# GLA output matmuls: block-diagonal queries replaced by one 64-row matmul per head, with the output banks, head schedule and stores regrouped by head

A Trainium2 kernel in raw Bass, reviewed for correctness before it was run.

## The reference

~~~python
import jax, jax.numpy as jnp
from jax import lax
import numpy as np
D_MODEL = 1024
BATCH = 1
SEQ = 4096
DEPTH = 1
CHUNK = 64
PLE_DIM = 256
GLA_HEADS = 4
GLA_DK = 64
GLA_DV = 128
GLA_WIDTH = GLA_HEADS * GLA_DV
GLA_QK = GLA_HEADS * GLA_DK
GATE_RANK = 16
GATE_TAU = 16.0
CONV_WIDTH = 512
CONV_K = 3
D_MIX = GLA_WIDTH + CONV_WIDTH
SPLITS = [GLA_QK, GLA_QK, GLA_WIDTH, GLA_WIDTH, GATE_RANK,
          CONV_WIDTH, CONV_WIDTH, CONV_WIDTH, CONV_WIDTH]
D_IN = int(sum(SPLITS))
EPS = 1e-6
kernel_name = "hybrid_gla_shortconv_block"
def _rmsnorm(x, w):
    xf = x.astype(jnp.float32)
    y = xf * lax.rsqrt(jnp.mean(xf * xf, axis=-1, keepdims=True) + EPS)
    return (y * w.astype(jnp.float32)).astype(x.dtype)
def _gla_chunked(q, k, v, log_a):
    b, s, h, dk = q.shape
    dv = v.shape[-1]
    nc = s // CHUNK
    qc = q.reshape(b, nc, CHUNK, h, dk).astype(jnp.float32)
    kc = k.reshape(b, nc, CHUNK, h, dk).astype(jnp.float32)
    vc = v.reshape(b, nc, CHUNK, h, dv).astype(jnp.float32)
    cum = jnp.cumsum(log_a.reshape(b, nc, CHUNK, h, dk).astype(jnp.float32), axis=2)
    cum_end = cum[:, :, -1:]
    k_dec = kc * jnp.exp(cum_end - cum)
    gamma = jnp.exp(cum_end[:, :, 0])
    d_state = jnp.einsum('bnchk,bnchv->bnhkv', k_dec, vc)
    def step(state, inp):
        g, ds = inp
        state = g[..., None] * state + ds
        return state, state
    init = jnp.zeros((b, h, dk, dv), jnp.float32)
    _, states = lax.scan(step, init, (jnp.moveaxis(gamma, 1, 0), jnp.moveaxis(d_state, 1, 0)))
    states = jnp.moveaxis(states, 0, 1)
    o = jnp.einsum('bnchk,bnhkv->bnchv', qc, states)
    return o.reshape(b, s, h, dv).astype(q.dtype)
def _causal_depthwise_conv(u, w, bias):
    up = jnp.pad(u, ((0, 0), (CONV_K - 1, 0), (0, 0)))
    s = u.shape[1]
    out = bias
    for j in range(CONV_K):
        out = out + w[j] * up[:, j:j + s]
    return out
def setup_inputs(seed: int = 0) -> dict:
    key = jax.random.key(seed)
    ks = jax.random.split(key, 16)
    f32 = jnp.float32
    x = jax.random.normal(ks[0], (BATCH, SEQ, D_MODEL), f32)
    p = jax.random.normal(ks[1], (DEPTH, BATCH, SEQ, PLE_DIM), f32)
    norm_w = 1.0 + 0.02 * jax.random.normal(ks[2], (DEPTH, D_MODEL), f32)
    w_in = jax.random.normal(ks[3], (DEPTH, D_MODEL, D_IN), f32) * D_MODEL ** -0.5
    w_alpha_up = jax.random.normal(ks[4], (DEPTH, GATE_RANK, GLA_QK), f32) * GATE_RANK ** -0.5
    b_alpha = 0.5 + 0.1 * jax.random.normal(ks[5], (DEPTH, GLA_QK), f32)
    gla_norm_w = 1.0 + 0.02 * jax.random.normal(ks[6], (DEPTH, GLA_DV), f32)
    conv_w = jax.random.normal(ks[7], (DEPTH, CONV_K, CONV_WIDTH), f32) * CONV_K ** -0.5
    conv_b = 0.02 * jax.random.normal(ks[8], (DEPTH, CONV_WIDTH), f32)
    w_out = jax.random.normal(ks[9], (DEPTH, D_MIX, D_MODEL), f32) * D_MIX ** -0.5
    w_ple = jax.random.normal(ks[10], (DEPTH, PLE_DIM, D_MODEL), f32) * PLE_DIM ** -0.5
    w_ple_gate = jax.random.normal(ks[11], (DEPTH, D_MODEL, D_MODEL), f32) * D_MODEL ** -0.5
    b_ple_gate = 0.02 * jax.random.normal(ks[12], (DEPTH, D_MODEL), f32)
    final_norm_w = 1.0 + 0.02 * jax.random.normal(ks[13], (D_MODEL,), f32)
    return {"x": x, "p": p, "norm_w": norm_w, "w_in": w_in, "w_alpha_up": w_alpha_up,
            "b_alpha": b_alpha, "gla_norm_w": gla_norm_w, "conv_w": conv_w, "conv_b": conv_b,
            "w_out": w_out, "w_ple": w_ple, "w_ple_gate": w_ple_gate, "b_ple_gate": b_ple_gate,
            "final_norm_w": final_norm_w}
def reference(x, p, norm_w, w_in, w_alpha_up, b_alpha, gla_norm_w, conv_w, conv_b,
              w_out, w_ple, w_ple_gate, b_ple_gate, final_norm_w):
    b, s, _ = x.shape
    idx = list(np.cumsum(SPLITS)[:-1])
    h = x
    for i in range(DEPTH):
        n = _rmsnorm(h, norm_w[i])
        z = n @ w_in[i]
        q, k, v, g_gla, a_low, cb, cc, cu, g_conv = jnp.split(z, idx, axis=-1)
        log_a = jax.nn.log_sigmoid((a_low @ w_alpha_up[i] + b_alpha[i]).astype(jnp.float32)) / GATE_TAU
        qh = q.reshape(b, s, GLA_HEADS, GLA_DK) * (GLA_DK ** -0.5)
        kh = k.reshape(b, s, GLA_HEADS, GLA_DK)
        vh = v.reshape(b, s, GLA_HEADS, GLA_DV)
        o_gla = _gla_chunked(qh, kh, vh, log_a.reshape(b, s, GLA_HEADS, GLA_DK))
        o_gla = _rmsnorm(o_gla, gla_norm_w[i]).reshape(b, s, GLA_WIDTH)
        y_gla = o_gla * jax.nn.silu(g_gla)
        y_conv = cb * _causal_depthwise_conv(cc * cu, conv_w[i], conv_b[i])
        y_conv = y_conv * jax.nn.silu(g_conv)
        h = h + jnp.concatenate([y_gla, y_conv], axis=-1) @ w_out[i]
        gate = jax.nn.sigmoid(h @ w_ple_gate[i] + b_ple_gate[i])
        h = h + gate * (p[i] @ w_ple[i])
    return _rmsnorm(h, final_norm_w)
_drawn_inputs = setup_inputs
def setup_inputs(seed=0):
    import zlib
    import numpy as np
    out = dict(_drawn_inputs(seed))
    spreads = {}
    factors = {'norm_w': 2.899,
     'b_alpha': 3.218,
     'gla_norm_w': 178.832,
     'conv_b': 67.267,
     'b_ple_gate': 200.0,
     'final_norm_w': 20.592,
     'w_ple_gate': 30.256,
     'p': 7.363,
     'w_ple': 7.373}
    for name, (base, spread) in spreads.items():
        noise = np.random.default_rng([zlib.crc32(name.encode()), seed]).standard_normal(out[name].shape)
        drawn = base * np.exp(spread * noise) if base else spread * noise
        out[name] = __import__('jax').numpy.asarray(drawn.astype(out[name].dtype))
    for name, factor in factors.items():
        out[name] = (out[name] * factor).astype(out[name].dtype)
    return out
~~~

## The kernel before

This version passed the check below.

Parts that the change does not touch are left out, as marked.

~~~python
from contextlib import ExitStack
import concourse.bass as bass
from concourse import mybir
P = 128
D_MODEL, SEQ = 1024, 4096
TB = 512
NB = SEQ // TB
KT = D_MODEL // P
HEADS, DK, DV = 4, 64, 128
QK, RANK, CHUNK = HEADS * DK, 16, 64
KA = QK + RANK
TT = TB // P
NCH = TB // CHUNK
PLE_K = 2
UP = 96
EPS = 1e-6
FIRST_AHEAD = 2
AHEAD_OF_MEAN, AHEAD_OF_KEYS = 22, 9
V_BY_DVE = 4
KA_BY_DVE = (0, 2)
HALF_A, HALF_B = slice(0, TB // 2), slice(TB // 2, TB)
BIG = D_MODEL * 4
ROW = TB * 4
F32 = mybir.dt.float32
F32R = mybir.dt.float32r
ACT = mybir.ActivationFunctionType
ALU = mybir.AluOpType
GLA = 0
LOG_EXP = "natural_log_exp_and_others"
V_NORM, V_GLA, V_CW, V_CB, V_BG, V_FIN = 0, 8, 9, 21, 25, 33
N_VEC = 41
W_KA, W_V, W_Q, W_G, N_W = 0, 4, 8, 10, 14
# ... lines 33 to 35 left out
NP = NB // 2
STEPS = 3 * NP
CONV_STEPS = 2 * NP
Q11, Q12, Q21, Q22 = range(4)
OPERAND = (Q11, Q11, Q12, Q21, Q11, Q22, Q21)
A_BANK = (2, 0, 1, 5)
C_BANK = (6, 3, 4, 7)
CC, CU, GC, CB = range(4)
ALL_STEPS = STEPS + NP
RING = 3
RES = 5
RESULT = ((0, 0), (1, 1), (1, 0), (0, 1))
PRODUCT = (P2, P5, P3, P4)
UNITS = tuple([(0, q) for q in range(4)] + [(1, 0), (1, 1), (2, 0), (2, 1), (1, 2), (1, 3), (2, 2), (2, 3)]
              + [(3, q) for q in range(4)])
FIRST_SQUARE = (0, 4)
ADDED = tuple(u for u in range(16) if u not in FIRST_SQUARE)
C_RING = (6, 3)
PLE_RING = (4, 7)
MAIN = (0, 1, 2)
O_BANK = (3, 4)
DS_BANK = (5, 6)
FIRST_ROOT = (3, 4)
SMALL = 7
H_SCALED, H_DONE = 1, 2
TILES = {GLA: 14}
PREP_STORES = (1, 1, 2, 2, 1, 7)
PLAIN = ((P1, 0, 0), (P2, 0, 1), (P4, 1, 1))
STRIPS = 4 * 2 * len(PLAIN)
STRIPS_OF = ((0, 0), (4, 1), (4, 1), (4, 1), (4, 1), (3, 1), (3, 1), (3, 1))
PLE_STRIPS = 4 * PLE_K
GATE_SLOTS = {NB: (1, 1, 1), NB + 1: (5, 3, 0), NB + 2: (5, 1, 1), NB + 3: (2,)}
LATE_STORES = (0, 0, 2, 1, 1, 4)
C_W0, C_W1, C_W2, C_GATED = range(1, 5)
def build(nc, xb, pb, w_ka, w_in, w_out, w_gate, w_ple, w_up, b_alpha, vectors, masks,
          out, y_scratch, h_scratch, n_scratch, w_scratch, g_scratch):
    with ExitStack() as ctx:
        def sb(name, shape, dt=F32):
            return ctx.enter_context(nc.sbuf_tensor(name, shape, dt))
        def sem(name):
            return ctx.enter_context(nc.semaphore(name))
        def over(name, shape, at, dt=F32):
            return nc.alloc_sbuf_tensor_at(name, shape, dt, offset=at)
        ps = [ctx.enter_context(nc.psum_tensor(f"bank{i}", [P, 512], F32)) for i in range(8)]
# ... lines 80 to 82 left out
        XH = sb("XH", [P, KT, TB], F32R)
        xl_at = (nc.sbuf_base + 31) // 32 * 32
        XL = sb("XL", [P, KT, TB], F32R)
# ... lines 86 to 96 left out
        WC = over("WC", [P, 7, 4, 2, 4, P], w_at, F32R)
        VH = over("VH", [P, 4, KT, P], w_at, F32R)
        VL = over("VL", [P, 4, KT, P], w_at + 4 * BIG, F32R)
        KAH = over("KAH", [P, KT, KA], w_at + 8 * BIG, F32R)
        KAL = over("KAL", [P, KT, KA], w_at + 8 * BIG + KT * KA * 4, F32R)
        qg_at = w_at + 8 * BIG + 2 * KT * KA * 4
        QG = over("QG", [P, 6, 2, KT, P], qg_at, F32R)
        L = over("L", [P, TT, QK], qg_at + 12 * BIG)
# ... lines 105 to 108 left out
        RQ = over("RQ", [P, 4, 4, TB], at)
# ... lines 110 to 112 left out
        PB = over("PB", [P, 5, TB], prep_at)
# ... lines 114 to 120 left out
        ka_at = at + 16 * ROW
        ka_sb = over("ka_sb", [P, TT, KA], ka_at)
        sq_at = ka_at + TT * KA * 4
        sq = over("sq", [P, 2, TB], sq_at)
        L_hi = over("L_hi", [P, 2, 2 * QK], sq_at, F32R)
        r_at = sq_at + 2 * ROW
        R = over("R", [P, TB], r_at)
        R_lo = over("R_lo", [P, TB], r_at, F32R)
        qd_at = r_at + ROW
        q_diag0 = over("q_diag0", [P, NCH, 2, CHUNK], qd_at)
        hist = over("hist", [P, NCH, 2, DV], qd_at + 2 * ROW)
        q_diag = [q_diag0, over("q_diag1", [P, NCH, 2, CHUNK], qd_at + 6 * ROW)]
        sg_at = qd_at + 8 * ROW
        sg = over("sg", [P, HEADS, TB], sg_at)
        hsq = over("hsq", [P, TB], sg_at + 4 * ROW)
        hsq_lo = over("hsq_lo", [P, TB], sg_at + 4 * ROW, F32R)
        sum_rows = over("sum_rows", [NCH, QK], sg_at + 4 * ROW)
        rt = over("rt", [P, TB], sg_at + 5 * ROW)
        sum_hi = over("sum_hi", [P, TB], sg_at + 6 * ROW, F32R)
        wup_raw = over("wup_raw", [UP, QK], sg_at + 6 * ROW)
        y_at = sg_at + 7 * ROW
        y_sb = over("y_sb", [P, 2, TB], y_at)
        EA = over("EA", [P, 4, TB], at + 16 * ROW)
        EB = over("EB", [P, 4, TB], at + 20 * ROW)
# ... lines 145 to 154 left out
        PL = over("PL", [P, 2, PLE_K, TB], w_at + 40 * ROW, F32R)
        PH = over("PH", [P, 2, PLE_K, TB], w_at + 44 * ROW, F32R)
        WPH = over("WPH", [P, PLE_K, KT, P], w_at + 48 * ROW, F32R)
        WPL = over("WPL", [P, PLE_K, KT, P], w_at + 52 * ROW, F32R)
# ... lines 159 to 277 left out
        GROUP = NCH // 2
# ... lines 279 to 358 left out
        def _(sp):
            def load_raw(dst, src, step):
                for c in range(4):
                    sp.dma_start(dst[:, 2 * c:2 * c + 2], src[:, 2 * c:2 * c + 2]).then_inc(raw_loaded[c], 16)
            def store_n(b):
                sp.wait_ge(n_ready, 8 * (b + 1))
                sp.dma_start(n_scratch[b], raw[:]).then_inc(n_stored, 16)
            def store_heads(b):
                for h in range(HEADS):
                    sp.wait_ge(head_step, 2 * (4 * b + h) + H_DONE)
                    tokens = slice(h % 2 * TB // 2, (h % 2 + 1) * TB // 2)
                    sp.dma_start(y_scratch[b, :, h // 2 * 2:h // 2 * 2 + 2, tokens],
                                 y_sb[:, h % 2].rearrange("p (h t) -> p h t", h=2)).then_inc(y_stored[h % 2], 16)
            def gla(b):
                if not is_last(b):
                    sp.wait_ge(x_lo, 8 * (b + 1))
                    sp.wait_ge(n_stored, 16 * (b + 1))
                    load_raw(raw, xb[b + 1], b + 1)
                if not is_first(b):
                    store_heads(b - 1)
                if not is_last(b):
                    store_n(b + 1)
# ... lines 381 to 410 left out
            def store_y(g, n, jj, t):
                sp.wait_ge(conv_step, conv_done(g, n))
                sp.dma_start(y_scratch[2 * (g % NP) + t, :, 4 + 2 * (g // NP) + jj], y_sb[:, n % 2]).then_inc(
                    y_stored[n % 2], 16)
            def conv(g):
# ... lines 416 to 539 left out
            for i in range(2):
                sp.dma_start(early_ka[i][:, 0:2 * KA], w_ka[:, 4 + 2 * i:6 + 2 * i].rearrange("p k c -> p (k c)")).then_inc(
                    early_loaded[i], 16)
            for c in range(4):
                sp.dma_start(raw[:, 2 * c:2 * c + 2, HALF_B], xb[0, :, 2 * c:2 * c + 2, HALF_B]).then_inc(
                    raw_loaded[c], 16)
            sp.dma_start(mask[:], masks[:, 0:P + 2]).then_inc(consts_loaded, 16)
            sp.dma_start(ident[:], masks[:, P + 2:]).then_inc(consts_loaded, 16)
            sp.dma_start(bias[:], b_alpha).then_inc(consts_loaded, 16)
            sp.wait_ge(memsets, 6)
            for i in range(3):
                sp.dma_start(wup_raw[32 * i:32 * i + RANK], w_up).then_inc(up_loaded, 16)
            for i in range(4):
                sp.dma_start(early_v[i], w_in[i]).then_inc(early_loaded[2 + i], 16)
            sp.wait_ge(first_n, 8)
            store_n(0)
            for b in range(NB):
                gla(b)
            first_weights()
# ... lines 559 to 572 left out
            for i in range(RES):
                groups = [n for n in range(4 * NP) if n % RES == i and n not in (4 * (NP - 1), 4 * (NP - 1) + 3)]
                sp.wait_ge(out_stored[i], h_count + 16 * len(groups))
            sp.wait_ge(last_stored, h_count + 16 * 4)
        @block.gpsimd
        def _(pool):
            pool.memset(ones[:].bitcast(F32), 1.0).then_inc(memsets, 1)
            pool.memset(eps[:], EPS).then_inc(memsets, 1)
            pool.memset(hist[:, NCH - 1], 0.0).then_inc(memsets, 1)
            for pair in range(2):
                pool.memset(q_diag[pair][:], 0.0).then_inc(memsets, 1)
            pool.memset(wup_raw[:], 0.0).then_inc(memsets, 1)
            pool.memset(member_of[:].bitcast(F32), 0.0).then_inc(memsets, 1)
            def source(n):
                if n < W_V:
                    return w_ka[:, 2 * n:2 * n + 2].rearrange("p k c -> p (k c)")
                return w_in[n - W_V]
            def load(n):
                if n >= W_Q + 2:
                    pool.wait_ge(w_ready, splits(n - 2))
# ... lines 593 to 596 left out
            for n in range(2):
                pool.wait_ge(stage_loaded[n], 16)
                pool.tensor_scalar(KAH[:, 2 * n:2 * n + 2], stage[:, n, 0:2 * KA].rearrange("p (k c) -> p k c", k=2),
                                   1.0, 0.0, ALU.mult, ALU.add).then_inc(w_hi, 1)
            for n in range(N_W):
                if n in KA_BY_DVE:
# ... lines 603 to 634 left out
                else:
                    pool.tensor_scalar(hi, src, 1.0, 0.0, ALU.mult, ALU.add).then_inc(w_hi, 1)
                    pool.wait_ge(w_hi, n - W_Q + 3)
                pool.tensor_tensor(lo, src, hi.bitcast(F32), ALU.subtract).then_inc(w_ready, 1)
# ... lines 639 to 872 left out
        def _(pe):
# ... lines 874 to 921 left out
            def main_bank(b, i):
                if i >= 3:
                    pe.wait_ge(evacuated, 14 * b + i - 2)
                elif not is_first(b):
                    pe.wait_ge(evacuated, 14 * b - (1, 0, 2)[i] if i != 2 else 14 * b - 2)
                return ps[MAIN[i % 3]]
            def ka_tile(b, t, after=None):
                tok = slice(t * P, t * P + P)
                big_tile(GLA, b, ka_place(b, t), main_bank(b, ka_place(b, t))[:, 0:KA],
                         lambda k: ((XH[:, k, tok], KAH[:, k]), (XH[:, k, tok], KAL[:, k]),
                                    (XL[:, k, tok], KAH[:, k])), after)
            def key_pair(half, after):
# ... lines 934 to 937 left out
                for k in range(KT):
# ... lines 939 to 953 left out
                    for acc_ap, tok in zip(banks, tokens):
                        mm = nc.tensor.matmul(acc_ap, XL[:, k, tok], KAH[:, k], start=False, stop=(k == KT - 1))
                        if k == KT - 1:
                            mm.then_inc(tile_done[GLA], 1)
                    after(k)
            def first_v_tile(b, after):
# ... lines 960 to 967 left out
                for k in range(KT):
                    mm = nc.tensor.matmul(bank, XH[:, k, tok], VL[:, :, k], start=False, stop=(k == KT - 1))
                mm.then_inc(tile_done[GLA], 1)
            def v_tile(b, t, after=None):
                if is_first(b):
                    pe.wait_ge(ka_lo, 2)
                    pe.wait_ge(w_ready, W_V - len(KA_BY_DVE))
                    pe.wait_ge(v_lo, V_BY_DVE)
                tok = slice(t * P, t * P + P)
                bank = main_bank(b, v_place(b, t))[:, :].rearrange("p (s c) -> p s c", s=4)
                big_tile(GLA, b, v_place(b, t), bank,
                         lambda k: ((XH[:, k, tok], VH[:, :, k]), (XH[:, k, tok], VL[:, :, k]),
                                    (XL[:, k, tok], VH[:, :, k])), after)
            def gla_tile(b, i, n, after=None, waits=None):
                weights(b, n)
                big_tile(GLA, b, i, main_bank(b, i)[:], stationary_w(QG[:, n - W_Q]), after, waits)
            def pair_out(b, pair, c):
                half = c // (NCH // 2)
                if c == 0 and pair == 0:
                    pe.wait_ge(s_updated, 2 * NCH * (b + 1))
                elif pair == 1 and c % (NCH // 2) == 0:
                    pe.wait_ge(head_step, 2 * (4 * b + half) + H_SCALED)
                bank = ps[O_BANK[half]][:].rearrange("p (h c t) -> p h c t", h=2, c=NCH // 2)
                mm = nc.tensor.matmul(bank[:, :, c % (NCH // 2)], hist[:, c, pair], q_diag[pair][:, c],
                                      start=True, stop=True)
                if c % (NCH // 2) == NCH // 2 - 1:
                    mm.then_inc(o_done, 1)
            def pair_half(b, pair, half):
                for c in range(NCH // 2 * half, NCH // 2 * (half + 1)):
                    pair_out(b, pair, c)
            def head_stat(b, h):
                if h == 0:
                    pe.wait_ge(decay, 2 * b + 2)
                elif h == 2 and is_last(b):
# ... lines 1002 to 1008 left out
            def turn_a(b):
                pe.wait_ge(evacuated, 14 * b + ka_place(b, 3) + 1)
                if is_first(b):
                    pe.wait_ge(x_root, 1)
                else:
                    pe.wait_ge(head_root, 4 * (b - 1) + 2)
                for t in range(TT):
                    mm = nc.tensor.transpose(ps[SMALL][0:UP, t * P:t * P + P], a_rep[:, t], ident[:])
                mm.then_inc(aT_done, 1)
            def logits(b, i):
                for t in range(2 * i, 2 * i + 2):
                    mm = nc.tensor.matmul(ps[SMALL][:, (t % 2) * QK:(t % 2) * QK + QK],
                                          aT[:, t * P:t * P + P], wup[:], start=True, stop=True)
                mm.then_inc(z_done, 1)
            def suffix_sums(b, i):
                pe.wait_ge(loga_split, 2 * b + i + 1)
                nc.tensor.matmul(ps[SMALL][:], suffix[:], L_hi[:, i], start=True, stop=False)
                nc.tensor.matmul(ps[SMALL][:], suffix[:], L_lo[:, i], start=False, stop=True).then_inc(cum_done, 1)
            def chunk_sums(b):
                for t in range(TT):
                    columns = slice(t % 2 * QK, t % 2 * QK + QK)
                    for part in (L_hi, L_lo):
                        mm = nc.tensor.matmul(ps[SMALL][0:NCH, 0:QK], member_of[:, NCH - 2 - 2 * t:2 * NCH - 2 - 2 * t],
                                              part[:, t // 2, columns], start=(t == 0 and part is L_hi),
                                              stop=(t == TT - 1 and part is L_lo))
                mm.then_inc(gm_done, 1)
            def turn_sums(b):
                for f in range(2):
                    mm = nc.tensor.transpose(ps[SMALL][:, f * NCH:f * NCH + NCH], sum_rows[:, f * P:f * P + P],
                                             ident[0:NCH, 0:NCH])
                mm.then_inc(gm_done, 1)
            def increments(b, group):
                for h in range(HEADS):
                    for ch in range(GROUP * group, GROUP * group + GROUP):
# ... lines 1043 to 1047 left out
                        if h == HEADS - 1:
                            mm.then_inc(ds_done, 1)
            def increment_waits(b, group):
                pe.wait_ge(kdec, 2 * b + group + 1)
                if group == 1:
                    pe.wait_ge(s_updated, 2 * (NCH * b + GROUP))
                else:
                    pe.wait_ge(evacuated, 14 * b + 8)
                    if not is_first(b):
                        pe.wait_ge(s_updated, 2 * NCH * b)
            def group_tile(b, i, n, group):
                gla_tile(b, i, n, halfway(lambda: increments(b, group)),
                         lambda k: increment_waits(b, group) if k == 3 else None)
            def gla(b):
                tail = not is_first(b)
# ... lines 1063 to 1070 left out
                def next_stats():
                    if not is_last(b):
                        free_small()
                        x_stats(b + 1)
                def first_sums():
                    pe.wait_ge(gamma_ready, 2 * b + 2)
                    suffix_sums(b, 0)
                if tail:
                    pair_half(b - 1, 0, 0)
                    v_tile(b, 0, lambda k: pair_half(b - 1, 0, 1) if k == 2 else None)
                    head_stat(b - 1, 0)
                    ka_tile(b, 0)
                    head_stat(b - 1, 1)
                    for t in range(1, 4):
                        ka_tile(b, t)
                    def turn_and_out(k):
                        if k % 4 == 1:
                            pair_half(b - 1, 1, k // 4)
                        if k == 3:
                            turn_a(b)
                    v_tile(b, 1, turn_and_out)
                    pe.wait_ge(aT_ready, b + 1)
                    logits(b, 0)
                    v_tile(b, 2, halfway(second_logits))
                    v_tile(b, 3, lambda k: head_stat(b - 1, 2) if k == 2 else None)
                    head_stat(b - 1, 3)
                else:
# ... lines 1098 to 1117 left out
                gla_tile(b, 10, W_G, lambda k: turn_sums(b) if k == 2 else first_sums() if k == 4 else None,
                         lambda k: pe.wait_ge(gamma_ready, 2 * b + 1) if k == 2 else None)
                pe.wait_ge(decay, 2 * b + 1)
                suffix_sums(b, 1)
# ... lines 1122 to 1130 left out
            def product_tile(g, i, q, hook):
# ... lines 1132 to 1144 left out
                for k in range(4):
# ... lines 1146 to 1158 left out
                    elif k == 3:
                        mm.then_inc(product_done, 1)
                    if hook is not None:
                        hook(16 * i + 4 * q + k)
            def wait_bank(g, i, q):
                if i == P1 and g == 0:
                    if q < 3:
                        pe.wait_ge(evacuated, 14 * NB - 2 + q)
                    else:
                        pe.wait_ge(s_updated, 2 * NCH * NB)
# ... lines 1169 to 1179 left out
                elif i == P2 and g == 0:
                    if q == 0:
                        pe.wait_ge(s_updated, 2 * NCH * NB)
                    elif q < 3:
                        pe.wait_ge(head_step, 2 * (HEADS * NB - 3 + q) + H_SCALED)
                    else:
                        pe.wait_ge(head_root, HEADS * NB)
# ... lines 1187 to 1212 left out
                    pe.wait_ge(g_sum, sums_to(p, 0, q + 2))
                elif i == P5:
                    pe.wait_ge(g_sum, sums_to(p, 2, q - 2))
                else:
                    pe.wait_ge(g_sum, sums_to(p, 1, q))
            def last_heads(k):
                last = NB - 1
                if k < 8:
                    pair_out(last, 0, k)
                if k == 9:
                    head_stat(last, 0)
                elif k == 14:
                    head_stat(last, 1)
                elif 20 <= k < 24:
                    pair_out(last, 1, k - 20)
                elif 26 <= k < 30:
                    pair_out(last, 1, k - 22)
                elif k == 31:
                    head_stat(last, 2)
                elif k == 37:
                    head_stat(last, 3)
            def ple_tile(t, m, acc_ap, tokens):
                for k in range(PLE_K):
                    nc.tensor.matmul(acc_ap, WPH[:, k, m], PH[:, t, k, tokens], start=(k == 0), stop=False)
                    nc.tensor.matmul(acc_ap, WPL[:, k, m], PH[:, t, k, tokens], start=False, stop=False)
                    mm = nc.tensor.matmul(acc_ap, WPH[:, k, m], PL[:, t, k, tokens], start=False,
                                          stop=(k == PLE_K - 1))
                return mm
            def ple_unit(p, c, q):
# ... lines 1242 to 1248 left out
                else:
                    pe.wait_ge(g_scaled, n - 1)
                ple_tile(t, 4 * half + q, ps[PLE_RING[n % 2]][:], slice(0, TB)).then_inc(ple_done, 1)
            def out_stats(p, t):
                n = 2 * p + 1 - t
# ... lines 1254 to 1256 left out
            def last_stats():
# ... lines 1258 to 1260 left out
                for q in range(4):
                    pe.wait_ge(g_sq, 16 * p + place(3, q) + 1)
                    mm = nc.tensor.matmul(bank, ones[:].bitcast(F32), EA[:, q], start=False, stop=(q == 3))
                mm.then_inc(out_mean, 1)
            def gate(p):
                g = STEPS + p
# ... lines 1267 to 1297 left out
                ple_unit(p, 3, 3)
                product_tile(g, P4, 3, None)
                last_stats()
            def turn_over(count):
                bank = ps[DS_BANK[0]][:].rearrange("p (i c) -> p i c", i=TT)
                for _ in range(count):
                    nc.tensor.matmul(bank, ones[:], ones[:].unsqueeze(1).broadcast_to([P, TT, P]), start=True, stop=True)
            pe.wait_ge(memsets, 1)
            turn_over(AHEAD_OF_MEAN)
            pe.wait_ge(memsets, 5)
            pe.wait_ge(first_sum, 7)
            first_mean_of(HALF_A).then_inc(first_mean, 1)
            turn_over(AHEAD_OF_KEYS)
            over_blocks(pe, gla, apart=2)
            for g in range(STEPS):
                step(g)
            for p in range(NP):
                gate(p)
        @block.scalar
        def _(act):
            def split_hi(step, src):
                for k in range(KT):
                    act.wait_ge(n_ready, 8 * step + k + 1)
                    if not (isinstance(step, int) and step == 0):
                        act.wait_ge(x_free, 8 * (step - 1) + k + 1)
                    nc.scalar.activation(XH[:, k], src[:, k], ACT.Copy).then_inc(x_hi, 1)
            def x_squares(s, ks):
                for k in ks:
# ... lines 1326 to 1331 left out
            def x_sum_out(s):
                act.wait_ge(x_sum, 7 * (s + 1))
                nc.scalar.activation(sum_hi[:], R[:], ACT.Copy).then_inc(x_sum_hi, 1)
            def x_rms(s):
                act.wait_ge(x_mean, s + 1)
                nc.scalar.activation(R[:], ps[SMALL][:], ACT.Ln, bias=eps[:], scale=1.0 / D_MODEL).then_inc(
                    x_root, 1)
                act.wait_ge(x_root, s + 1)
                nc.scalar.activation(R[:], R[:], ACT.Exp, scale=-0.5).then_inc(x_rstd, 1)
            def first_square(half, loaded, ks, done):
                for k in ks:
# ... lines 1343 to 1345 left out
            def first_rms(half, mean, root, rstd):
# ... lines 1347 to 1349 left out
                act.wait_ge(root, 1)
                nc.scalar.activation(ps[FIRST_ROOT[half is HALF_B]][:, half], R[:, half], ACT.Exp, scale=-0.5).then_inc(
                    rstd, 1)
            def evacuate(b, i, dst, src, func=ACT.Copy, scale=1.0):
                wait_tile(act, GLA, b, i)
                nc.scalar.activation(dst, src, func, scale=scale).then_inc(evacuated, 1)
            def ka_out(b, t):
                if not is_first(b):
# ... lines 1358 to 1362 left out
                nc.scalar.activation(a_rep[:, t].rearrange("p (i r) -> p i r", r=RANK),
                                     bank[:, QK:KA].unsqueeze(1).broadcast_to([P, UP // RANK, RANK]),
                                     ACT.Copy).then_inc(evacuated, 1)
            def v_out(b, t):
                if not is_first(b):
                    act.wait_ge(ds_done, NCH * b)
                evacuate(b, v_place(b, t), v_sb[:, t], ps[MAIN[v_place(b, t) % 3]][:])
            def q_out(b, t):
                if not is_first(b):
                    act.wait_ge(o_done, HEADS * b)
                wait_tile(act, GLA, b, 8 + t)
                for odd in range(2):
                    rows = slice(DK * odd, DK * odd + DK)
                    mm = nc.scalar.activation(
                        q_diag[t][rows, :, odd], ps[MAIN[(8 + t) % 3]][rows, :].rearrange("p (c t) -> p c t", c=NCH),
                        ACT.Copy, scale=DK ** -0.5)
                mm.then_inc(evacuated, 1)
            def g_out(b, h):
                if not is_first(b):
                    act.wait_ge(head_step, 2 * (4 * (b - 1) + h // 2 * 2 + 1) + H_DONE)
                evacuate(b, 10 + h, sg[:, h], ps[MAIN[(10 + h) % 3]][:], ACT.Silu)
            def head_squares(b, h):
                act.wait_ge(o_done, 4 * b + h + 1)
                if h > 0:
                    act.wait_ge(head_mean, 4 * b + h)
                nc.scalar.activation(hsq[:], ps[O_BANK[h % 2]][:], ACT.Square)
                nc.scalar.activation(sum_hi[:], ps[O_BANK[h % 2]][:], ACT.Square).then_inc(head_sq, 1)
            def head_rms(b, h):
                act.wait_ge(head_mean, 4 * b + h + 1)
                if h > 0:
                    act.wait_ge(head_step, 2 * (4 * b + h - 1) + H_SCALED)
                nc.scalar.activation(rt[:], ps[SMALL][:], ACT.Ln, bias=eps[:], scale=1.0 / DV).then_inc(
                    head_root, 1)
                act.wait_ge(head_root, 4 * b + h + 1)
                nc.scalar.activation(rt[:], rt[:], ACT.Exp, scale=-0.5).then_inc(head_rstd, 1)
            def a_out(b):
                act.wait_ge(aT_done, b + 1)
                if not is_first(b):
                    act.wait_ge(kdec, 2 * b)
                nc.scalar.activation(aT[:], ps[SMALL][0:UP, :], ACT.Copy).then_inc(aT_hi, 1)
            def log_sigmoid(b):
                act.wait_ge(z_neg, b + 1)
# ... lines 1405 to 1414 left out
            def gamma_out(b):
# ... lines 1416 to 1418 left out
                nc.scalar.activation(gamma[:].rearrange("p f c -> p (f c)"), ps[SMALL][:, 0:2 * NCH],
                                     ACT.Copy).then_inc(gamma_ready, 1)
            def gla(b):
                tail = not is_first(b)
# ... lines 1423 to 1687 left out
            def key_hi(i):
                act.wait_ge(early_loaded[i], 16)
                nc.scalar.activation(KAH[:, 2 * i + 4:2 * i + 6],
                                     early_ka[i][:, 0:2 * KA].rearrange("p (k c) -> p k c", k=2),
                                     ACT.Copy).then_inc(ka_hi, 1)
            def value_hi(tiles):
                for i in tiles:
                    act.wait_ge(early_loaded[2 + i], 16)
                    nc.scalar.activation(VH[:, i], early_v[i].rearrange("p (k c) -> p k c", k=KT), ACT.Copy).then_inc(
                        v_hi, 1)
            act.wait_ge(memsets, 5)
            nc.scalar.preload_act_table_set(LOG_EXP)
            first_square(HALF_A, first_loaded, range(KT), first_sq)
            key_hi(0)
            first_rms(HALF_A, first_mean, first_root, first_rstd)
            key_hi(1)
            for k in range(KT):
                first_square(HALF_B, raw_loaded, range(2 * k, min(2 * k + 2, KT)), x_sq)
                act.wait_ge(first_n, k + 1)
                nc.scalar.activation(XH[:, k, HALF_A], raw[:, k, HALF_A], ACT.Copy).then_inc(first_hi, 1)
                if k in (4, 5):
                    value_hi((k - 4,))
            first_rms(HALF_B, x_mean, x_root, x_rstd)
            for k in range(KT):
                act.wait_ge(n_ready, k + 1)
                nc.scalar.activation(XH[:, k, HALF_B], raw[:, k, HALF_B], ACT.Copy).then_inc(x_hi, 1)
                if k < 2:
                    ka_out(0, k)
                elif k in (3, 5):
                    value_hi((2 + k // 5,))
            act.wait_ge(consts_loaded, 48)
            nc.scalar.activation(suffix[:], mask[:, 0:P], ACT.Copy).then_inc(suffix_ready, 1)
            act.wait_ge(memsets, 7)
            nc.scalar.activation(member_of[:, NCH - 2:NCH], member, ACT.Copy).then_inc(suffix_ready, 1)
            act.wait_ge(up_loaded, 48)
            nc.scalar.activation(wup[:], wup_raw[:], ACT.Copy).then_inc(up_hi, 1)
            over_blocks(act, gla, apart=2)
            for g in range(STEPS):
                step(g)
            for p in range(NP):
                gate(p)
        @block.vector
        def _(dve):
# ... lines 1731 to 1745 left out
            def normalise(step, ks):
                for k in ks:
                    if k % 2 == 0:
                        dve.wait_ge(raw_loaded[k // 2], 16 * (step + 1))
                    nc.vector.scalar_tensor_tensor(out=raw[:, k], in0=raw[:, k],
                                                   scalar=vec[:, V_NORM + k:V_NORM + k + 1], in1=R[:],
                                                   op0=ALU.mult, op1=ALU.mult).then_inc(n_ready, 1)
            def split_squares(b, h):
                dve.wait_ge(head_sq, 4 * b + h + 1)
                nc.vector.tensor_tensor(hsq_lo[:], hsq[:], sum_hi[:].bitcast(F32), ALU.subtract).then_inc(
                    head_split, 1)
            def head(b, h):
                n = 4 * b + h
                pair, half = h // 2, h % 2
                tokens = slice(half * TB // 2, (half + 1) * TB // 2)
                flat = y_sb[:, h % 2].rearrange("p (h t) -> p h t", h=2)
                dve.wait_ge(head_rstd, n + 1)
                if not (is_first(b) and h < 2):
                    dve.wait_ge(y_stored[h % 2], 16 * (2 * b + h // 2))
                nc.vector.scalar_tensor_tensor(out=y_sb[:, h % 2], in0=ps[O_BANK[h % 2]][:],
                                               scalar=vec[:, V_GLA:V_GLA + 1], in1=rt[:],
                                               op0=ALU.mult, op1=ALU.mult).then_inc(head_step, 1)
                dve.wait_ge(head_step, 2 * n + H_SCALED)
                dve.wait_ge(evacuated, 14 * b + 12 + 2 * pair)
                nc.vector.tensor_tensor(flat, flat, sg[:, 2 * pair:2 * pair + 2, tokens], ALU.mult).then_inc(
                    head_step, 1)
            def a_low(b):
                dve.wait_ge(aT_hi, b + 1)
                rows = slice(32, 32 + RANK)
                nc.vector.tensor_tensor(aT[rows], ps[SMALL][rows, :], aT[rows].bitcast(F32),
                                        ALU.subtract).then_inc(aT_ready, 1)
            def add_bias(b, i):
                dve.wait_ge(z_done, 2 * b + i + 1)
                if i == 0 and not is_first(b):
# ... lines 1780 to 1782 left out
            def minus_abs(b):
# ... lines 1784 to 1787 left out
                nc.vector.scalar_tensor_tensor(out=tmp[:].rearrange("p i c -> p (i c)"), in0=z, scalar=-1.0,
                                               in1=z, op0=ALU.mult, op1=ALU.min).then_inc(z_neg, 1)
            def log_decay(b):
                dve.wait_ge(z_log, b + 1)
# ... lines 1792 to 1804 left out
            def decay_k(b, i):
                dve.wait_ge(decay, 2 * b + i + 1)
                k = ka_sb[:, 2 * i:2 * i + 2, 0:QK]
                nc.vector.tensor_tensor(k, k, tmp[:, i].rearrange("p (t c) -> p t c", t=2), ALU.mult).then_inc(
                    kdec, 1)
            def state(b, ch):
                dve.wait_ge(ds_done, NCH * b + GROUP * (ch // GROUP + 1))
                if ch == 0:
                    dve.wait_ge(gamma_ready, 2 * b + 2)
                    if not is_first(b):
                        dve.wait_ge(o_done, HEADS * b)
                if not (is_first(b) and ch == 0):
                    dve.wait_ge(s_updated, 2 * (NCH * b + ch))
                for f in range(2):
                    nc.vector.scalar_tensor_tensor(out=hist[:, ch, f], in0=hist[:, (ch - 1) % NCH, f],
                                                   scalar=gamma[:, f, ch:ch + 1],
                                                   in1=ps[DS_BANK[ch % 2]][:, ds_cols(ch, f)],
                                                   op0=ALU.mult, op1=ALU.add).then_inc(s_updated, 1)
            def gla(b):
                tail = not is_first(b)
# ... lines 1825 to 2155 left out
            def first_normalise(half, k, done):
                nc.vector.scalar_tensor_tensor(out=raw[:, k, half], in0=raw[:, k, half],
                                               scalar=vec[:, V_NORM + k:V_NORM + k + 1],
                                               in1=ps[FIRST_ROOT[half is HALF_B]][:, half],
                                               op0=ALU.mult, op1=ALU.mult).then_inc(done, 1)
            def first_low(half, k, hi_done, done):
                dve.wait_ge(hi_done, k + 1)
                nc.vector.tensor_tensor(XL[:, k, half], raw[:, k, half], XH[:, k, half].bitcast(F32),
                                        ALU.subtract).then_inc(done, 1)
            dve.wait_ge(memsets, 5)
            for k in range(1, KT):
                first_sums(HALF_A, k, first_sq, first_sum)
            dve.wait_ge(w_hi, 1)
            key_low(0, stage[:, 0, 0:2 * KA])
            dve.wait_ge(ka_hi, 1)
            key_low(2, early_ka[0][:, 0:2 * KA])
            dve.wait_ge(vec_loaded, 16)
            dve.wait_ge(first_rstd, 1)
            for k in range(KT + FIRST_AHEAD):
# ... lines 2175 to 2191 left out
            rows = slice(64, 64 + RANK)
            nc.vector.tensor_tensor(wup[rows], wup_raw[rows], wup[rows].bitcast(F32), ALU.subtract).then_inc(up_ready, 1)
            over_blocks(dve, gla, apart=2)
            block_lo(0)
# ... lines 2196 to 2202 left out
def kernel(x, p, norm_w, w_in, w_alpha_up, b_alpha, gla_norm_w, conv_w, conv_b,
# ... lines 2204 to 2239 left out
    args = [nc.dram_tensor(n, a.shape, F32, kind="ExternalInput").ap() for n, a in arrays.items()]
    args.append(nc.dram_tensor("out_dram", (NB, P, KT, TB), F32, kind="ExternalOutput").ap())
    args.append(nc.dram_tensor("y_scratch", (NB, P, KT, TB), F32).ap())
    args.append(nc.dram_tensor("h_scratch", (NB, P, KT, TB), F32).ap())
    args.append(nc.dram_tensor("n_scratch", (NB, P, KT, TB), F32).ap())
    args.append(nc.dram_tensor("w_scratch", (4, 7, P, 4 * 2 * TB), F32).ap())
    args.append(nc.dram_tensor("g_scratch", (2, P, PLE_K * D_MODEL), F32).ap())
# ... lines 2247 to 2251 left out
~~~

## The change

The query tile is kept as plain rows instead of being spread into a zero-padded block-diagonal tile. Each chunk then runs two 64-row matmuls, one per head of the pair. Each of the two output banks now holds one head over all 512 tokens instead of two heads over half the tokens, so the gate multiply and the store to `y_scratch` become plain contiguous rows. Two memsets and one ScalarE instruction per query tile disappear, and the PE issue points of the heads are moved to suit the new completion order.

~~~diff
--- before.py
+++ after.py
@@ -126,11 +126,10 @@
         r_at = sq_at + 2 * ROW
         R = over("R", [P, TB], r_at)
         R_lo = over("R_lo", [P, TB], r_at, F32R)
         qd_at = r_at + ROW
-        q_diag0 = over("q_diag0", [P, NCH, 2, CHUNK], qd_at)
         hist = over("hist", [P, NCH, 2, DV], qd_at + 2 * ROW)
-        q_diag = [q_diag0, over("q_diag1", [P, NCH, 2, CHUNK], qd_at + 6 * ROW)]
+        q_rows = [over("q_rows0", [P, TB], qd_at), over("q_rows1", [P, TB], qd_at + 6 * ROW)]
         sg_at = qd_at + 8 * ROW
         sg = over("sg", [P, HEADS, TB], sg_at)
         hsq = over("hsq", [P, TB], sg_at + 4 * ROW)
         hsq_lo = over("hsq_lo", [P, TB], sg_at + 4 * ROW, F32R)
@@ -365,11 +364,9 @@
                 sp.dma_start(n_scratch[b], raw[:]).then_inc(n_stored, 16)
             def store_heads(b):
                 for h in range(HEADS):
                     sp.wait_ge(head_step, 2 * (4 * b + h) + H_DONE)
-                    tokens = slice(h % 2 * TB // 2, (h % 2 + 1) * TB // 2)
-                    sp.dma_start(y_scratch[b, :, h // 2 * 2:h // 2 * 2 + 2, tokens],
-                                 y_sb[:, h % 2].rearrange("p (h t) -> p h t", h=2)).then_inc(y_stored[h % 2], 16)
+                    sp.dma_start(y_scratch[b, :, h], y_sb[:, h % 2]).then_inc(y_stored[h % 2], 16)
             def gla(b):
                 if not is_last(b):
                     sp.wait_ge(x_lo, 8 * (b + 1))
                     sp.wait_ge(n_stored, 16 * (b + 1))
@@ -545,9 +542,9 @@
                     raw_loaded[c], 16)
             sp.dma_start(mask[:], masks[:, 0:P + 2]).then_inc(consts_loaded, 16)
             sp.dma_start(ident[:], masks[:, P + 2:]).then_inc(consts_loaded, 16)
             sp.dma_start(bias[:], b_alpha).then_inc(consts_loaded, 16)
-            sp.wait_ge(memsets, 6)
+            sp.wait_ge(memsets, 4)
             for i in range(3):
                 sp.dma_start(wup_raw[32 * i:32 * i + RANK], w_up).then_inc(up_loaded, 16)
             for i in range(4):
                 sp.dma_start(early_v[i], w_in[i]).then_inc(early_loaded[2 + i], 16)
@@ -578,10 +575,8 @@
         def _(pool):
             pool.memset(ones[:].bitcast(F32), 1.0).then_inc(memsets, 1)
             pool.memset(eps[:], EPS).then_inc(memsets, 1)
             pool.memset(hist[:, NCH - 1], 0.0).then_inc(memsets, 1)
-            for pair in range(2):
-                pool.memset(q_diag[pair][:], 0.0).then_inc(memsets, 1)
             pool.memset(wup_raw[:], 0.0).then_inc(memsets, 1)
             pool.memset(member_of[:].bitcast(F32), 0.0).then_inc(memsets, 1)
             def source(n):
                 if n < W_V:
@@ -981,16 +976,17 @@
             def gla_tile(b, i, n, after=None, waits=None):
                 weights(b, n)
                 big_tile(GLA, b, i, main_bank(b, i)[:], stationary_w(QG[:, n - W_Q]), after, waits)
             def pair_out(b, pair, c):
-                half = c // (NCH // 2)
                 if c == 0 and pair == 0:
                     pe.wait_ge(s_updated, 2 * NCH * (b + 1))
-                elif pair == 1 and c % (NCH // 2) == 0:
-                    pe.wait_ge(head_step, 2 * (4 * b + half) + H_SCALED)
-                bank = ps[O_BANK[half]][:].rearrange("p (h c t) -> p h c t", h=2, c=NCH // 2)
-                mm = nc.tensor.matmul(bank[:, :, c % (NCH // 2)], hist[:, c, pair], q_diag[pair][:, c],
-                                      start=True, stop=True)
+                elif c == 0:
+                    pe.wait_ge(head_step, 2 * (4 * b + 1) + H_SCALED)
+                for odd in range(2):
+                    rows = slice(DK * odd, DK * odd + DK)
+                    tokens = slice(CHUNK * c, CHUNK * c + CHUNK)
+                    mm = nc.tensor.matmul(ps[O_BANK[odd]][:, tokens], hist[rows, c, pair], q_rows[pair][rows, tokens],
+                                          start=True, stop=True)
                 if c % (NCH // 2) == NCH // 2 - 1:
                     mm.then_inc(o_done, 1)
             def pair_half(b, pair, half):
                 for c in range(NCH // 2 * half, NCH // 2 * (half + 1)):
@@ -1076,17 +1072,19 @@
                     pe.wait_ge(gamma_ready, 2 * b + 2)
                     suffix_sums(b, 0)
                 if tail:
                     pair_half(b - 1, 0, 0)
-                    v_tile(b, 0, lambda k: pair_half(b - 1, 0, 1) if k == 2 else None)
+                    pair_half(b - 1, 0, 1)
+                    v_tile(b, 0, lambda k: None)
                     head_stat(b - 1, 0)
                     ka_tile(b, 0)
                     head_stat(b - 1, 1)
                     for t in range(1, 4):
                         ka_tile(b, t)
                     def turn_and_out(k):
-                        if k % 4 == 1:
-                            pair_half(b - 1, 1, k // 4)
+                        if k == 5:
+                            pair_half(b - 1, 1, 0)
+                            pair_half(b - 1, 1, 1)
                         if k == 3:
                             turn_a(b)
                     v_tile(b, 1, turn_and_out)
                     pe.wait_ge(aT_ready, b + 1)
@@ -1218,19 +1216,17 @@
             def last_heads(k):
                 last = NB - 1
                 if k < 8:
                     pair_out(last, 0, k)
-                if k == 9:
+                if k == 12:
                     head_stat(last, 0)
-                elif k == 14:
+                elif k == 16:
                     head_stat(last, 1)
-                elif 20 <= k < 24:
-                    pair_out(last, 1, k - 20)
-                elif 26 <= k < 30:
-                    pair_out(last, 1, k - 22)
-                elif k == 31:
+                elif 24 <= k < 32:
+                    pair_out(last, 1, k - 24)
+                elif k == 39:
                     head_stat(last, 2)
-                elif k == 37:
+                elif k == 44:
                     head_stat(last, 3)
             def ple_tile(t, m, acc_ap, tokens):
                 for k in range(PLE_K):
                     nc.tensor.matmul(acc_ap, WPH[:, k, m], PH[:, t, k, tokens], start=(k == 0), stop=False)
@@ -1303,9 +1299,9 @@
                 for _ in range(count):
                     nc.tensor.matmul(bank, ones[:], ones[:].unsqueeze(1).broadcast_to([P, TT, P]), start=True, stop=True)
             pe.wait_ge(memsets, 1)
             turn_over(AHEAD_OF_MEAN)
-            pe.wait_ge(memsets, 5)
+            pe.wait_ge(memsets, 3)
             pe.wait_ge(first_sum, 7)
             first_mean_of(HALF_A).then_inc(first_mean, 1)
             turn_over(AHEAD_OF_KEYS)
             over_blocks(pe, gla, apart=2)
@@ -1370,20 +1366,16 @@
             def q_out(b, t):
                 if not is_first(b):
                     act.wait_ge(o_done, HEADS * b)
                 wait_tile(act, GLA, b, 8 + t)
-                for odd in range(2):
-                    rows = slice(DK * odd, DK * odd + DK)
-                    mm = nc.scalar.activation(
-                        q_diag[t][rows, :, odd], ps[MAIN[(8 + t) % 3]][rows, :].rearrange("p (c t) -> p c t", c=NCH),
-                        ACT.Copy, scale=DK ** -0.5)
-                mm.then_inc(evacuated, 1)
+                nc.scalar.activation(q_rows[t][:], ps[MAIN[(8 + t) % 3]][:], ACT.Copy, scale=DK ** -0.5).then_inc(
+                    evacuated, 1)
             def g_out(b, h):
                 if not is_first(b):
                     act.wait_ge(head_step, 2 * (4 * (b - 1) + h // 2 * 2 + 1) + H_DONE)
                 evacuate(b, 10 + h, sg[:, h], ps[MAIN[(10 + h) % 3]][:], ACT.Silu)
             def head_squares(b, h):
-                act.wait_ge(o_done, 4 * b + h + 1)
+                act.wait_ge(o_done, 4 * b + h // 2 * 2 + 2)
                 if h > 0:
                     act.wait_ge(head_mean, 4 * b + h)
                 nc.scalar.activation(hsq[:], ps[O_BANK[h % 2]][:], ACT.Square)
                 nc.scalar.activation(sum_hi[:], ps[O_BANK[h % 2]][:], ACT.Square).then_inc(head_sq, 1)
@@ -1694,9 +1686,9 @@
                 for i in tiles:
                     act.wait_ge(early_loaded[2 + i], 16)
                     nc.scalar.activation(VH[:, i], early_v[i].rearrange("p (k c) -> p k c", k=KT), ACT.Copy).then_inc(
                         v_hi, 1)
-            act.wait_ge(memsets, 5)
+            act.wait_ge(memsets, 2)
             nc.scalar.preload_act_table_set(LOG_EXP)
             first_square(HALF_A, first_loaded, range(KT), first_sq)
             key_hi(0)
             first_rms(HALF_A, first_mean, first_root, first_rstd)
@@ -1716,9 +1708,9 @@
                 elif k in (3, 5):
                     value_hi((2 + k // 5,))
             act.wait_ge(consts_loaded, 48)
             nc.scalar.activation(suffix[:], mask[:, 0:P], ACT.Copy).then_inc(suffix_ready, 1)
-            act.wait_ge(memsets, 7)
+            act.wait_ge(memsets, 5)
             nc.scalar.activation(member_of[:, NCH - 2:NCH], member, ACT.Copy).then_inc(suffix_ready, 1)
             act.wait_ge(up_loaded, 48)
             nc.scalar.activation(wup[:], wup_raw[:], ACT.Copy).then_inc(up_hi, 1)
             over_blocks(act, gla, apart=2)
@@ -1755,20 +1747,18 @@
                 nc.vector.tensor_tensor(hsq_lo[:], hsq[:], sum_hi[:].bitcast(F32), ALU.subtract).then_inc(
                     head_split, 1)
             def head(b, h):
                 n = 4 * b + h
-                pair, half = h // 2, h % 2
-                tokens = slice(half * TB // 2, (half + 1) * TB // 2)
-                flat = y_sb[:, h % 2].rearrange("p (h t) -> p h t", h=2)
+                flat = y_sb[:, h % 2]
                 dve.wait_ge(head_rstd, n + 1)
                 if not (is_first(b) and h < 2):
                     dve.wait_ge(y_stored[h % 2], 16 * (2 * b + h // 2))
                 nc.vector.scalar_tensor_tensor(out=y_sb[:, h % 2], in0=ps[O_BANK[h % 2]][:],
                                                scalar=vec[:, V_GLA:V_GLA + 1], in1=rt[:],
                                                op0=ALU.mult, op1=ALU.mult).then_inc(head_step, 1)
                 dve.wait_ge(head_step, 2 * n + H_SCALED)
-                dve.wait_ge(evacuated, 14 * b + 12 + 2 * pair)
-                nc.vector.tensor_tensor(flat, flat, sg[:, 2 * pair:2 * pair + 2, tokens], ALU.mult).then_inc(
+                dve.wait_ge(evacuated, 14 * b + 12 + h // 2 * 2)
+                nc.vector.tensor_tensor(flat, flat, sg[:, h], ALU.mult).then_inc(
                     head_step, 1)
             def a_low(b):
                 dve.wait_ge(aT_hi, b + 1)
                 rows = slice(32, 32 + RANK)
@@ -2161,9 +2151,9 @@
             def first_low(half, k, hi_done, done):
                 dve.wait_ge(hi_done, k + 1)
                 nc.vector.tensor_tensor(XL[:, k, half], raw[:, k, half], XH[:, k, half].bitcast(F32),
                                         ALU.subtract).then_inc(done, 1)
-            dve.wait_ge(memsets, 5)
+            dve.wait_ge(memsets, 3)
             for k in range(1, KT):
                 first_sums(HALF_A, k, first_sq, first_sum)
             dve.wait_ge(w_hi, 1)
             key_low(0, stage[:, 0, 0:2 * KA])
~~~

## The check

The check is the build for the chip, then a run in the instruction-level simulator with its race detector on. The run must end, and the outputs must be finite and agree with the reference within bounds. The ways it can end:

A. it passes
B. a data race: two accesses to the same memory (SBUF, PSUM or DRAM) that nothing orders, a PSUM bank conflict among them
C. a semaphore race: a wait that different increments can meet, or an increment or clear that is not ordered with a wait and can change what the wait sees
D. deadlock or hang: instructions wait on each other for ever, whether the build finds the cycle, the simulator stops, or the run times out
E. NaN or inf turns up in an output or on the way
F. wrong values: finite, but they differ from the reference by more than the check allows
G. a read of memory that was never written or still holds another tile's data, or an access out of bounds
H. the build refuses the kernel: no space, an operand or instruction that the hardware rules do not allow, or a check of the builder such as low-precision accumulation
I. the chip stops the program with an error

## The review, before the run

**Layout and numerics.** `q_rows[t]` is [128, 512], with head 2t on rows 0–63 and head 2t+1 on rows 64–127. `hist[rows, c, pair]` uses the same split. The product lands in `ps[O_BANK[odd]][:, 64c:64c+64]`, so bank `h % 2` holds head `h = 2*pair + odd`. That matches `sg[:, h]` and `y_scratch[b, :, h]`. The removed terms were products with zero, so the values are unchanged. `q_out` writes all of `q_rows` before any read.

**Row tiles.** Operands start at partition 0 or 64 on both sides. The Trainium skill's PSUM page says two row tiles writing one bank and quadrant collide. Here rows 0–63 always write bank 3 and rows 64–127 always write bank 4. Each matmul is its own start/stop group, as before.

**o_done.** It is raised at c=3 and c=7, on the odd matmul: 2 per pair and 4 per block, as before. A bank is now complete only after c=7. `head_squares` waits `4 * b + h // 2 * 2 + 2`, giving 4b+2 for heads 0 and 1 and 4b+4 for heads 2 and 3. Safe.

**Bank reuse.** Pair 1 waits `head_step >= 2 * (4 * b + 1) + H_SCALED` = 8b+3. DVE has then read both banks, and ACT's squares precede through `head_sq`, the mean and `head_rstd`. Pair 0 of the next block keeps the single `s_updated` wait, which already covered both banks.

**Memset counts.** The order is now ones 1, eps 2, hist 3, wup_raw 4, member_of 5. The waits are SP 4, PE 1 then 3, ACT 2 then 5, DVE 3. Each covers what its engine uses, and no shown wait exceeds 5.

**Memory.** Each `q_rows` tile takes one ROW inside the old two-ROW slot. `EB` spans at+20 to 24 ROW and covers `q_rows0` and the start of `hist` (chunk 0, part of chunk 1). Pair 1 reads those chunks at PE indices 24 and 25. If the second product fills `EB[:, 3]`, its last matmul comes at index 31, after both reads.

**Other counts.** `evacuated` still rises once per q tile. Heads 0/1 wait 14b+12 and heads 2/3 wait 14b+14, which covers `sg[:, h]`. Each head still makes one `y_stored` increment of 16.

**Steady-state deadlock.** Both halves of pair 1 now sit at k=5 of `v_tile(b, 1)`, after `turn_a` at k=3. The k=5 wait for head 1 scaled existed before. `turn_a` needs `ka_out(b, 3)` and head 1's root. One cycle would need ACT to place `head_squares(b-1, 2)` before `ka_out(b, 3)`. The ka tile finishes before `v_tile(b, 1)` starts, so that order would be odd, though ACT's sequence is not shown.

**Last block.** The new indices are stat 0 at 12, stat 1 at 16, pair 1 at 24–31, stat 2 at 39, stat 3 at 44. Product P2 waits for head 2 scaled at q=1 and head 3 scaled at q=2.
- If P2 were product 2, q=1 would start at index 36, before stat 2 at 39, and PE would hang.
- `PLAIN` pairs P2 with weight quadrant (0,1), hence activation quadrant Q21. `OPERAND` has Q21 at positions 3 and 6. `PRODUCT = (P2, P5, P3, P4)` fits positions 3 to 6.
- So P2 is product 3, its waits fall at 52, 56 and 60, and stats 2 and 3 precede them.

The second and third products start at 16 and 32 and probably need earlier results copied out of the A banks. Stat 1 moved from 14 to 16 and stat 2 from 31 to 39. One hang would need ACT or DVE to put the first copy after `head_rms(last, 1)`, another an early copy after `head_rms(last, 2)`. Copies ordered by availability (3, 7, 11, 15, then 19, 23, 27, 31) meet their deadlines.

**Least trust:** the new indices in `last_heads` against the ACT and DVE order of step 0, which is not shown.

A 70%, B 6%, C 1%, D 15%, E 1%, F 3%, G 1%, H 2%, I 1%

Forecast: A.

## The result

The version passed the check. It also gave the right result on a Trainium2 chip.

## Which parts matter

Each of these was run through the same check:

- the change without its part at lines 1385 to 1720 (from `act.wait_ge(o_done, 4 * b + h + 1)`) of the kernel before: deadlocked ("DeadlockException: Deadlock detected! / simulate(): machine quiescent with 16 timeline(s) still parked — deadlock: /   core 0 I-11750: parked on SemWait { wait: SyncWait { sync_type: semaphore, id: 102, ant_name: Some("memsets"), wait_mode: sem_ge_imm, wait_value: Some(7), wait_reg: None }, receive_overhead_ns: 8 }")
- the change without its part at lines 1759 to 2165 (from `pair, half = h // 2, h % 2`) of the kernel before: gave wrong values ("output 0 (1, 4096, 1024): relative error 8.563e-01 (under 2e-2 is asked for); farthest at (0, 1021, 818): 42.58822250366211 for -52.71674346923828")

## Why

**Memset count.** Pool now raises `memsets` five times in the lines shown: `ones`, `eps`, `hist[:, NCH - 1]`, `wup_raw` and `member_of`. Before, two `q_diag` memsets stood between `hist` and `wup_raw` and made seven. Every wait except PE's first, for 1, was lowered, and each still covers what its engine uses: ACT 2 for `eps`, DVE and PE 3, SP 4 for `wup_raw`, ACT 5 for `member_of`.

The first run decides this. With lines 1385 to 1720 left as before, ACT keeps `act.wait_ge(memsets, 7)`, which stands before `over_blocks(act, gla, apart=2)`. On the holder's side, the `member_of` memset is Pool's fifth and last increment shown. The count stops at 5 and ACT parks; the tool message reports a park on a `memsets` wait for 7. This is an unreachable count, not a cycle.

**Gate and layout.** Bank `O_BANK[odd]` now holds one head over 512 tokens, through `ps[O_BANK[odd]][:, tokens]`. The gate must be `sg[:, h]` and the store `y_scratch[b, :, h]`.

The second run decides the gate. With the old `head`, the 512 columns are read as two heads of 256 tokens. For an even head, tokens 256–511 meet the next head's gate for tokens 0–255. For an odd head, tokens 0–255 meet the previous head's gate for tokens 256–511. Half of the products are wrong, hence the relative error of 8.563e-01. That run also kept the DVE wait at 5, which the five memsets still meet, so it does not explain the error.

**Bank completeness.** `o_done` still rises four times per block, but a bank is whole only after c = 7. `act.wait_ge(o_done, 4 * b + h // 2 * 2 + 2)` asks for 4b+2 or 4b+4. The odd head's last matmul carries the increment, and the Trainium skill's TensorE page says matmuls complete in program order, so the even head's is done too. The old wait, 4b+1 for head 0, would let ACT read bank 3 with columns 256–511 still to be written. That slip alone was not run: the first run restores it too, but stops before reaching it.

**Bank reuse.** Pair 1 overwrites both banks from c = 0 and waits once, for `2 * (4 * b + 1) + H_SCALED`. DVE has then read head 0 and head 1. Keeping the old first wait on head 0 would leave bank 4 unprotected (not run).

**Row tiles.** Rows 0–63 write bank 3 and rows 64–127 write bank 4. The PSUM page says that two row tiles writing one bank and quadrant collide; separate banks avoid that.

**Query rows.** From the second block on, `q_out` waits `o_done` at `HEADS * b` before rewriting `q_rows`, and one activation fills the whole tile, so no zeroing is needed.

**Issue points.** In the last block pair 1 runs at hooks 24–31, and statistics 2 and 3 at 39 and 44. Bank 3 of P2 waits for head 2 scaled, and bank 4 for head 3 scaled. If P2 is product 3, as the operand table suggests, those waits fall at 52 and 56. In the other blocks both halves of pair 1 follow `turn_a` in `v_tile(b, 1)`.

The passing check shows that these placements do not hang. The ACT and DVE sequences are left out, so the evidence does not settle how much slack remains, or which lines keep the reuse of `EB` over `hist` safe. The changes on the PE and store side were not run separately.

## On a chip

A simulator pass leaves open whether concurrent row-tile matmuls at rows 0–63 and 64–127 behave on silicon; the PSUM page says that two of them in one bank and quadrant raise an error or give wrong sums, and although the check lists PSUM bank conflicts under data races, nothing shown says whether it covers two row tiles of the PE array. The code sends them to separate banks, and the reported Trainium2 run gave the right result.

## The review in hindsight

The forecast was right. The deciding steps were counts and index maps: "The order is now ones 1, eps 2, hist 3, wup_raw 4, member_of 5", with no shown wait above 5, and "That matches `sg[:, h]` and `y_scratch[b, :, h]`". The two runs with a part left out failed at exactly these places: a wait for 7, and a gate in the old layout.

The review also saw that "A bank is now complete only after c=7" and checked the new `head_squares` wait against it, and it placed pair 1's single wait on head 1 rather than head 0.

Its largest remaining doubt, a hang in the last block, was worked through by inferring that P2 is product 3 from `PLAIN`, `OPERAND` and `PRODUCT`. That gives waits at 52 and 56, after statistics 2 and 3. The rest of that doubt hung on ACT and DVE order not printed, and it was fairly left as a chance of 15% rather than closed. The `EB` overlap was closed only under a stated condition, which the pass supports but does not prove line by line. The runs show no flaw in the argument.

## What to carry to other kernels

When a change removes instructions that raise a semaphore, recount the total and every wait on it in all engines; one wait left at the old total parks its engine for ever, as the run with `memsets` at 7 showed. When a change regroups what a bank holds, follow the new index map through every later multiply and store, since a leftover old slice can have a legal shape and give finite wrong values. Where two row tiles of the PE array may run at once, check that they do not write one PSUM bank and quadrant, which the PSUM page says collide; separate banks avoid that.
